# A change to a kernel

A Trainium2 kernel in raw Bass. Each change is traced through the code before it is run; then its result is given, and at the end why.

## The inputs

From the reference program:

~~~python
D_MODEL = 1024
BATCH = 1
SEQ = 1024
DEPTH = 1
SSM_GROUP = 16
SSM_STATE = 64
SSM_WIDTH = D_MODEL // 2
SSM_GROUPS = SSM_WIDTH // SSM_GROUP
HEAD_DIM = 64
ATTN_PATTERNS = ((128, 1), (512, 4), (2048, 16))
N_PATTERNS = len(ATTN_PATTERNS)
HEADS_PER_PATTERN = (D_MODEL // 2) // HEAD_DIM
N_ATTN_HEADS = N_PATTERNS * HEADS_PER_PATTERN
ATTN_WIDTH = N_ATTN_HEADS * HEAD_DIM
ATTN_OUT = HEADS_PER_PATTERN * HEAD_DIM
BLOCK = 128
N_IN = SSM_WIDTH + 3 * ATTN_WIDTH + 2 * D_MODEL
D_FF = 2816
CONV_WIDTH = 3
EPS = 1e-6
kernel_name = "hybrid_s5_dilated_attn_convffn"
_drawn_inputs = setup_inputs
def setup_inputs(seed: int = 0) -> dict:
    key = jax.random.key(seed)
    ks = jax.random.split(key, 24)
    f32 = jnp.float32
    def nrm(k, shape, scale):
        return jax.random.normal(k, shape, f32) * scale
    gp = (DEPTH, SSM_GROUPS, SSM_STATE)
    return {
        'x': nrm(ks[0], (BATCH, SEQ, D_MODEL), 1.0),
        'norm_mix_g': 1.0 + nrm(ks[1], (DEPTH, D_MODEL), 0.02),
        'w_in': nrm(ks[2], (DEPTH, D_MODEL, N_IN), D_MODEL ** -0.5),
        'ssm_lambda_re': -0.5 * jnp.exp(nrm(ks[3], gp, 0.05)),
        'ssm_lambda_im': jnp.broadcast_to(jnp.pi * jnp.arange(SSM_STATE, dtype=f32), gp) + nrm(ks[4], gp, 0.01),
        'ssm_log_dt': jax.random.uniform(ks[5], (DEPTH, SSM_GROUPS), f32, math.log(1e-3), math.log(1e-1)),
        'ssm_b_re': nrm(ks[6], (DEPTH, SSM_GROUPS, SSM_STATE, SSM_GROUP), (2 * SSM_GROUP) ** -0.5),
        'ssm_b_im': nrm(ks[7], (DEPTH, SSM_GROUPS, SSM_STATE, SSM_GROUP), (2 * SSM_GROUP) ** -0.5),
        'ssm_c_re': nrm(ks[8], (DEPTH, SSM_GROUPS, SSM_GROUP, SSM_STATE), SSM_STATE ** -0.5),
        'ssm_c_im': nrm(ks[9], (DEPTH, SSM_GROUPS, SSM_GROUP, SSM_STATE), SSM_STATE ** -0.5),
        'ssm_d': nrm(ks[10], (DEPTH, SSM_WIDTH), 1.0),
        'glu_w_val': nrm(ks[11], (DEPTH, SSM_WIDTH, D_MODEL), SSM_WIDTH ** -0.5),
        'glu_w_gate': nrm(ks[12], (DEPTH, SSM_WIDTH, D_MODEL), SSM_WIDTH ** -0.5),
        'q_norm_g': 1.0 + nrm(ks[13], (DEPTH, HEAD_DIM), 0.02),
        'k_norm_g': 1.0 + nrm(ks[14], (DEPTH, HEAD_DIM), 0.02),
        'w_attn_up': nrm(ks[15], (DEPTH, ATTN_OUT, D_MODEL), ATTN_OUT ** -0.5),
        'w_out': nrm(ks[16], (DEPTH, D_MODEL, D_MODEL), D_MODEL ** -0.5),
        'norm_ffn_g': 1.0 + nrm(ks[17], (DEPTH, D_MODEL), 0.02),
        'ffn_w_gate': nrm(ks[18], (DEPTH, D_MODEL, D_FF), D_MODEL ** -0.5),
        'ffn_w_up': nrm(ks[19], (DEPTH, D_MODEL, D_FF), D_MODEL ** -0.5),
        'ffn_conv_w': nrm(ks[20], (DEPTH, CONV_WIDTH, D_FF), CONV_WIDTH ** -0.5),
        'ffn_conv_b': nrm(ks[21], (DEPTH, D_FF), 0.01),
        'ffn_w_down': nrm(ks[22], (DEPTH, D_FF, D_MODEL), D_FF ** -0.5),
    }
def setup_inputs(seed=0):
    import zlib
    import numpy as np
    out = dict(_drawn_inputs(seed))
    spreads = {}
    factors = {'norm_mix_g': 6.747,
     'ssm_lambda_re': 8.0,
     'ssm_lambda_im': 2.804,
     'ssm_log_dt': 2.904,
     'ssm_b_re': 3.929,
     'ssm_b_im': 3.977,
     'ssm_c_re': 3.93,
     'ssm_c_im': 4.009,
     'q_norm_g': 8.0,
     'k_norm_g': 8.0,
     'norm_ffn_g': 3.701,
     'ffn_conv_b': 8.0}
    for name, (base, spread) in spreads.items():
        noise = np.random.default_rng([zlib.crc32(name.encode()), seed]).standard_normal(out[name].shape)
        drawn = base * np.exp(spread * noise) if base else spread * noise
        out[name] = __import__('jax').numpy.asarray(drawn.astype(out[name].dtype))
    for name, factor in factors.items():
        out[name] = (out[name] * factor).astype(out[name].dtype)
    return out
~~~

## The kernel

This version passes the check below. Parts that the changes do not touch are left out, as marked.

~~~python
from contextlib import ExitStack
import numpy as np
import concourse.bass as bass
from concourse import mybir
F32 = mybir.dt.float32
F32R = mybir.dt.float32r
ALU = mybir.AluOpType
ACT = mybir.ActivationFunctionType
P = 128
T = 1024
D = 1024
KC = D // P
HT = 512
DH = 64
HEADS = 8
HP = HEADS // 2
DIL = (1, 4, 16)
NPAT = len(DIL)
# ... lines 19 to 22 left out
NGROUP = 32
GC = 16
NST = 64
CH = 8
NCH = T // CH
GB = 8
FF = 2816
NF = FF // P
EXP_LN_SET = 6
B_ALOOP, B_AEND, B_U3 = 3, 33, 39
B_E1, B_E2, B_F, B_G, B_D, B_END = 40, 56, 72, 80, 124, 146
GB0_STEPS = (6, 8, 10, 11)
G_E2, G_F, G_G, G_D = 112, 160, 176, 264
class Chain:
    def __init__(self, eng, sem):
        self.eng, self.sem, self.base, self.n = eng, sem, 0, 0
    def link(self, ins):
        self.n += 1
        ins.then_inc(self.sem, 1)
        self.eng.wait_ge(self.sem, self.base + self.n)
    def enter(self, i, per):
        self.start, self.per = self.base + self.n, per
        self.base, self.n = self.start + i * per, 0
    def leave(self, trips):
        assert self.n == self.per, f"steps of one iteration: {self.n}"
        self.base, self.n = self.start + trips * self.per, 0
def bass_hybrid_block(nc, xT, wblocks, wup, masks, consts, gmix, gffn, gqk, lam, bmat, cmat, dsk, cw, smallc, out):
    ctx = ExitStack()
    with ctx:
        def sem(name):
            return ctx.enter_context(nc.semaphore(name))
        def tensors(stack):
            return lambda name, shape, dt=F32: stack.enter_context(nc.sbuf_tensor(name, shape, dt))
# ... lines 56 to 61 left out
        sb = tensors(ctx)
        cst_s = sb("cst_s", [P, 3, P])
        ident, blk_ones, ones = cst_s[:, 0], cst_s[:, 1], cst_s[:, 2]
        small = sb("small", [P, 3])
        sgn, gns, epsc = small[:, 0:1], small[:, 1:2], small[:, 2:3]
        gm = sb("gm", [P, KC])
        gf = sb("gf", [P, KC])
        gq = sb("gq", [P, 2])
        dsk_s = sb("dsk_s", [P, HP])
        cws = sb("cws", [P, NF, 4])
# ... lines 72 to 82 left out
        sb = tensors(h_stack)
        hhi = sb("hhi", [P, KC, T], F32R)
        hlo = sb("hlo", [P, KC, T], F32R)
        with ExitStack() as s:
# ... lines 87 to 90 left out
            vt = sb("vt", [P, T])
            sp = sb("sp", [P, 4, 2, 256])
            ptr = sb("ptr", [P, 2, HT])
# ... lines 94 to 102 stand in the diff
            x0 = sb("x0", [P, KC, T])
            rs0 = sb("rs0", [P, T])
            sb("over_vt", [P, T])
            rt0 = sb("rt0", [P, 2, NGROUP, NCH + 1])
            rtc, rts = rt0[:, 0], rt0[:, 1]
        with ExitStack() as s:
# ... lines 109 to 112 left out
            rn = sb("rn", [P, 2, HT])
            mx = sb("mx", [P, 2])
            negm = sb("negm", [P, 8, 2])
            den = sb("den", [P, 8, 2])
# ... lines 117 to 127 stand in the diff
            gp = sb("gp", [P, GB, CH, GC])
            gg = sb("gg", [P, GB, CH + 1, GC])
# ... lines 130 to 145 left out
            rt = sb("rt", [P, 2, GB, NCH + 1])
# ... lines 147 to 185 left out
        bank = [ctx.enter_context(nc.psum_tensor(f"bank{i}", [P, HT], F32)) for i in range(8)]
        b_proj, b_nb, b_s, b_t, b_o = bank[0:2], bank[2], bank[3:5], bank[5], bank[6:8]
# ... lines 188 to 204 stand in the diff
        zb_out = [sem(f"zb_out{i}") for i in range(2)]
        bc_in, tb_done, gt_done, gp_done = sem("bc_in"), sem("tb_done"), sem("gt_done"), sem("gp_done")
        tr_done, w1_done, kt_done, m_in = (sem(x) for x in ("tr_done", "w1_done", "kt_done", "m_in"))
        u_in, rt_in, v_done, state_done, y_done, y_ev, y_out = (
            sem(x) for x in ("u_in", "rt_in", "v_done", "state_done", "y_done", "y_ev", "y_out"))
        mm_zero = sem("mm_zero")
        y_in, ydu, yg_done, ysplit_hi, ysplit = [sem(f"y_in{i}") for i in range(HP)], sem("ydu"), sem("yg_done"), sem("ysplit_hi"), sem("ysplit")
        sga_done, sgt_done, zb_in, z_done = (sem(x) for x in ("sga_done", "sgt_done", "zb_in", "z_done"))
        zs_hi, zs_lo = sem("zs_hi"), sem("zs_lo")
        t2_done, kt_ev, ln_done = sem("t2_done"), sem("kt_ev"), sem("ln_done")
        xr_in = [sem(f"xr_in{i}") for i in range(2)]
        x1_done, x1_out = sem("x1_done"), sem("x1_out")
        hx_done, hhi_done, h_lo = sem("hx_done"), sem("hhi_done"), sem("h_lo")
        gcopy, cv_done, gelu_done, ff_done, pad_done = (sem(x) for x in ("gcopy", "cv_done", "gelu_done", "ff_done", "pad_done"))
        acc_done = sem("acc_done")
        fs_hi, fs_lo, down_used = sem("fs_hi"), sem("fs_lo"), sem("down_used")
        down_done, x1r_in, out_ready, out_done = sem("down_done"), sem("x1r_in"), sem("out_ready"), sem("out_done")
# ... lines 222 to 227 left out
        def natural(ap, g, h):
            dil = DIL[g]
            v = ap.rearrange("p (i r) -> p r i", r=dil)
            return half(ap, h).rearrange("p (r i) -> p r i", r=1) if dil == 1 else v[:, h * dil // 2:(h + 1) * dil // 2, :]
        def split2(ap, g):
            dil = DIL[g]
            return ap.rearrange("p (r i) -> p r i", r=1 if dil == 1 else dil // 2)
        def keys(g, s):
            return 0 if (g == 0 and s > 0) or (g == 1 and s % 2) else P
        def stage_a(eng, slot, ublock, enter=None, leave=None):
            slot(0, 0, 0, None, None, None)
            with eng.Fori(0, HP - 1) as hp:
                if enter:
                    enter(hp)
                b = B_ALOOP + 10 * hp
                slot(3 * hp + 1, 1, b, 3 * hp, 0, hp)
                slot(3 * hp + 2, 2, b + 3, 3 * hp + 1, 1, hp)
                ublock(hp, b + 6)
                slot(3 * hp + 3, 0, b + 7, 3 * hp + 2, 2, hp)
            if leave:
                leave(HP - 1)
            last = 3 * (HP - 1)
# ... lines 250 to 255 stand in the diff
            def load(n, src, par, cols=1024, first=False):
# ... lines 257 to 268 stand in the diff
            for g in range(NPAT):
                sp_.dma_start(mask[g][:], masks[g, 0]).then_inc(mask_in[g], 16)
            load(2, wblocks[2], 0)
# ... lines 272 to 278 left out
            def load_uu(it):
                for n in range(CH):
                    sp_.dma_start(uu[GC * n:GC * (n + 1)],
                                  u_scr.rearrange("(b g c) (j k) -> j b c g k", g=GB, c=GC, k=NCH)[CH - 1 - n, it]).then_inc(u_in, 16)
# ... lines 283 to 294 left out
            sp_.wait_ge(u_out, 16 * HP + 1)
            load_uu(0)
            load(B_E1 + 2, wup[0], 0, HT)
            sp_.wait_ge(smx_done, 8 * 12)
            sp_.wait_ge(o_out, 16 * HP)
            for q in range(HP - 1):
# ... lines 301 to 309 stand in the diff
                    load_uu(it)
                    sp_.wait_ge(state_done, it)
                    load_rt(it)
                b = B_E1 + 4 * it
                if not last:
                    sp_.wait_ge(gp_done, it + 1)
                    load_bc(it + 1)
                if not first:
                    load(b + 2, wblocks[B_E1 + 2 * it + 1], 0)
                    load(b + 3, wup[2 * it + 1], 1, HT)
                if not last:
                    load(b + 4, wblocks[B_E1 + 2 * it + 2], 0)
                    load(b + 5, wup[2 * it + 2], 1, HT)
                else:
                    load(b + 4, wblocks[48], 0)
                    load(b + 5, wblocks[49], 1)
                for p in range(2):
                    if last and p == 1:
                        sp_.wait_ge(y_done, 2 * HP)
                        for q in range(HP):
                            load_y(q)
                    sp_.wait_ge(zb_done, 4 * it + 2 * p + 4)
                    sp_.dma_start(zb_scr[2 * it + p], zb[:, p, :]).then_inc(zb_out[p], 16)
# ... lines 333 to 347 left out
            for p in range(2):
                sp_.dma_start(xin[:, p, :], xT[p]).then_inc(xr_in[p], 16)
            for m in range(2, KC):
                load(B_F + m, wblocks[64 + m], m % 2)
                sp_.wait_ge(x1_done, 2 * (m - 1) + 4)
                sp_.dma_start(xin[:, m % 2, :], xT[m]).then_inc(xr_in[m % 2], 16)
# ... lines 354 to 369 left out
        def _(pool):
            chain = Chain(pool, pool_c)
            def lo(n, par, cols=1024):
# ... lines 373 to 379 stand in the diff
                pool.wait_ge(bc_in, 32 * (it + 1))
                cr, ci = (x.rearrange("p (b g) n -> p b g n", g=GB)[:, it].unsqueeze(3).broadcast_to([P, GB, CH, GC])
                          for x in (ccr[:], cci[:]))
                b0, b1 = (b_in[:, i].unsqueeze(2).broadcast_to([P, GB, CH, GC]) for i in range(2))
# ... lines 384 to 386 left out
                pool.sem_inc(tb_done, 1)
            def c_table(it, dst, x, y, lo_, n, done):
# ... lines 389 to 394 left out
                pool.sem_inc(done, 1)
# ... lines 396 to 399 left out
            def slot(n, g, b, a, ag, hp):
                par0 = {0: 0, 1: 1, 2: 0}.get(g)
                for j in range(12):
# ... lines 403 to 405 left out
                    if n is not None and j in (3, 5, 7, 9):
                        gi = (j - 3) // 2
                        pool.wait_ge(rn_done, 4 * n + gi + 1)
                        pool.wait_ge(pev, 2 * (b + gi // 2) + gi % 2 + 1)
                        dst = by_residue((qn if gi < 2 else kn)[g][:, :], g, gi % 2)
                        src = rn[:, gi % 2, :].rearrange("p (i r) -> p i r", r=DIL[g])
                        pool.tensor_tensor(dst, dst, src, ALU.mult).then_inc(nrm_done, 1)
                    if a is not None and ag > 0 and j in (10, 11):
# ... lines 414 to 422 stand in the diff
                        tb_table(0)
                    if n is None and j == 4:
                        lo(B_E1 + 1, 1)
                        g_table(0)
                        gp_table(0)
                if a is None:
# ... lines 429 to 439 stand in the diff
                lo(b + 1, 1, HT)
                if not last:
                    pool.wait_ge(kt_done, it + 1)
                    tb_table(it + 1)
                lo(b + 2, 0)
                lo(b + 3, 1, HT)
                if not last:
                    pool.wait_ge(y_done, 2 * it + 2)
                    g_table(it + 1)
                lo(b + 4, 0)
                if not last:
                    gp_table(it + 1)
# ... lines 452 to 464 left out
            pool.sem_inc(z_done, 2)
            with pool.Fori(0, KC) as m:
# ... lines 467 to 470 left out
                for h in range(2):
                    pool.wait_ge(sga_done, 2 * m + h + 3)
# ... lines 473 to 496 left out
        def _(pe):
# ... lines 498 to 509 left out
            def by_chunk(split, base, outs):
                for k in range(KC):
                    pe.wait_ge(split, base + k + 1)
                    for bk, par, h in outs:
# ... lines 514 to 520 stand in the diff
                for h in range(2):
                    m_ = nc.tensor.matmul(bank[h][:], ones, sqk[:, h, :], start=k == 0, stop=k == KC - 1)
                m_.then_inc(ssx_done, 1)
            def ublock(hp, n):
# ... lines 525 to 537 left out
            def slot(n, g, b, a, ag, hp):
                par0 = {0: 0, 1: 1, 2: 0}.get(g)
                for j in range(12):
# ... lines 541 to 607 left out
                    if n is not None and j in (2, 4, 6, 8):
                        gi = (j - 2) // 2
# ... lines 610 to 613 left out
                        else:
                            pe.wait_ge(ln_done, 4 * n + gi)
                        nc.tensor.matmul(b_nb[:], blk_ones, sq[:, gi % 2, :], start=True, stop=True).then_inc(ss_done, 1)
                    if a is not None and j in (9, 11):
                        h = (j - 9) // 2
                        pe.wait_ge(stat_done, 2 * a + h + 1)
                        if h:
                            pe.wait_ge(m_read, 2 * a + 2)
# ... lines 622 to 626 left out
                    if a is not None and j in (10, 11):
                        h = j - 10
                        if h:
                            pe.wait_ge(d_read, 2 * a + 2)
# ... lines 631 to 634 left out
                        last.then_inc(dt_done, 1)
# ... lines 636 to 638 left out
            def tables(it, first=False):
                pe.wait_ge(tb_done, it + 1)
                if not first:
                    pe.wait_ge(y_ev, 2 * it)
                for sub in range(2):
                    for q4 in range(4):
# ... lines 645 to 650 stand in the diff
                        gl = 4 * sub + q4
                        last = nc.tensor.matmul(bank[6 + sub][0:GC, q4 * P:(q4 + 1) * P], tb[:, gl, 0, :],
# ... lines 653 to 664 left out
            def chunk_outputs(it):
# ... lines 666 to 668 left out
                for sub in range(2):
                    for q4 in range(4):
                        gl = 4 * sub + q4
                        ps = bank[4 + sub][:, q4 * P:(q4 + 1) * P]
# ... lines 673 to 676 left out
            def gate(m, par, h, part):
                if part == 0:
                    pe.wait_ge(sg_done, 2 * m + h + 1)
# ... lines 680 to 682 left out
            def up(m, par, h):
                pe.wait_ge(zb_done, 2 * m + h + 1)
                mm3(bank[2 + h][:], par, cols, range(HP), ohi, olo, h, True, True).then_inc(groups, 1)
            def e1(it):
                for p in range(2):
                    m, n = 2 * it + p, B_E1 + 4 * it + 2 * p
                    ready(n)
                    gate(m, 0, 0, 0)
# ... lines 691 to 696 stand in the diff
                    gate(m, 0, 1, 1)
                    if p == 0:
                        chunk_inputs(it)
                    ready(n + 1)
                    up(m, 1, 0)
                    up(m, 1, 1)
            ready(B_E1 + 1)
            gate(1, 1, 0, 0)
# ... lines 705 to 710 stand in the diff
            pe.wait_ge(osplit, HP)
            for p in range(2):
                ready(B_E1 + 2 + p)
                up(p, p, 0)
                up(p, p, 1)
            chunk_outputs(0)
# ... lines 717 to 723 stand in the diff
                for h in range(2):
                    pe.wait_ge(sga_done, 2 * m + h + 1)
                    mm3(bank[h][:], 0, cols, range(KC), hhi, hlo, h, True, True).then_inc(groups, 1)
                ready(n + 1)
                pe.wait_ge(ysplit, HP)
                for w in range(2):
                    for h in range(2):
                        pe.wait_ge(t2_done, 2 * m + h + 1)
                        mm3(bank[2 + 2 * w + h][:], 1, lambda k: (4 * w + k) * P, range(HP), yhi, ylo, h, True, True).then_inc(groups, 1)
# ... lines 733 to 783 left out
        def _(act):
            def exp_ln_set():
# ... lines 786 to 791 stand in the diff
            act.wait_ge(prep_b, 1)
            for n in range(1, 9):
                act.activation(mg[:, n], pr[:, 1], ACT.Exp, scale=float(n))
            act.activation(pr[:, 6], pr[:, 4], ACT.Sin)
            act.activation(pr[:, 7], pr[:, 5], ACT.Sin).then_inc(prep_a, 1)
            exp_ln_set()
            def norm(which, rs, b0, hxb):
                for h in range(2):
                    act.wait_ge(ssx_done, KC + (1 + h if which else 0))
                    chain.link(act.activation(half(rs[:], h), bank[b0 + h][:], ACT.Ln, scale=1.0 / D, bias=epsc))
                    act.activation(half(rs[:], h), half(rs[:], h), ACT.Exp, scale=-0.5).then_inc(rs_done, 1)
# ... lines 803 to 809 stand in the diff
                    act.wait_ge(ssx_done, k - 1)
                act.activation((sq, rn)[k % 2][:].rearrange("p a t -> p (a t)"), x0[:, k, :], ACT.Square).then_inc(xsq_done, 1)
            norm(0, rs0, 0, [hx[:], utmp[:].rearrange("p j k -> p (j k)")])
            def ublock(hp, n):
                pass
            def slot(n, g, b, a, ag, hp):
                for j in range(12):
                    if n is not None and j % 2 and j < 8:
                        gi = j // 2
                        act.wait_ge(groups, 2 * (b + gi // 2) + gi % 2 + 1)
                        if gi >= 2:
                            act.wait_ge(ss_done, 4 * n + gi - 1)
                        act.activation(sq[:, gi % 2, :], b_proj[gi % 2][:], ACT.Square).then_inc(sq_done, 1)
                    if a is not None and 2 <= j < 10:
                        s_ = j - 2
                        act.wait_ge(t_done, 8 * a + s_ + 1)
                        src, dst = (x.rearrange("p (h q) -> p h q", h=2)[:, :, keys(ag, s_):] for x in (b_t[:], ptr[:, s_ % 2, :]))
                        act.activation(dst, src, ACT.Copy).then_inc(tev, 1)
                    if n is not None and j in (2, 4, 6, 8):
                        gi = (j - 2) // 2
                        act.wait_ge(ss_done, 4 * n + gi + 1)
                        if not isinstance(n, int) or n or gi >= 2:
                            act.wait_ge(nrm_done, 4 * n + gi - 1)
                        act.activation(rn[:, gi % 2, :], b_nb[:], ACT.Ln, scale=1.0 / DH, bias=epsc).then_inc(ln_done, 1)
                        act.wait_ge(ln_done, 4 * n + gi + 1)
                        act.activation(rn[:, gi % 2, :], rn[:, gi % 2, :], ACT.Exp, scale=-0.5).then_inc(rn_done, 1)
# ... lines 836 to 842 left out
                    if a is not None and j == 8 and not isinstance(hp, int):
                        act.dma_start(mask[ag][:], masks[ag, hp + 1]).then_inc(mask_in[ag], 16)
# ... lines 845 to 857 stand in the diff
                    act.wait_ge(u_out, 16 * HP + 1)
                else:
                    act.wait_ge(y_out, 16 * CH * it)
                for sub in range(2):
                    act.wait_ge(tr_done, 2 * it + sub + 1)
                    v = bank[4 + sub][:].rearrange("p (g s) -> p g s", s=P)
                    r = slice(4 * sub, 4 * sub + 4)
# ... lines 865 to 885 stand in the diff
                        act.wait_ge(y_done, 2 * it + sub + 1)
                        act.activation(w1p[:, 4 * sub:4 * sub + 4], bank[4 + sub][:].rearrange("p (g s) -> p g s", s=P),
                                       ACT.Copy).then_inc(y_ev, 1)
                    act.wait_ge(y_ev, 2 * it + 2)
                    for i in range(CH):
                        act.dma_start(y_scr.rearrange("(b g c) (i k) -> i b c g k", g=GB, c=GC, k=NCH)[i, it],
                                      w1p[GC * i:GC * (i + 1)]).then_inc(y_out, 16)
            act.sem_inc(sg_done, 2)
# ... lines 894 to 901 stand in the diff
                    act.wait_ge(ysplit, q - 1)
# ... lines 903 to 909 left out
            def e2(m, last=False):
                for h in range(2):
                    act.wait_ge(groups, G_E2 + 6 * m + h + 1)
                    act.wait_ge(z_done, 2 * m + h + 1)
                    act.activation(sg2[:, h, :], bank[h][:], ACT.Sigmoid).then_inc(sga_done, 1)
# ... lines 915 to 935 left out
            with act.Fori(0, NF // 2) as f2:
                for p in range(2):
                    f = 2 * f2 + p
                    for h in range(2):
                        act.wait_ge(groups, G_G + 8 * f2 + 4 * p + h + 1)
                        act.activation(gbuf[:, p, 2 + h * HT:2 + (h + 1) * HT], bank[4 * p + h][:], ACT.Copy).then_inc(gcopy, 1)
# ... lines 942 to 949 left out
        def _(dve):
            V = nc.vector
            chain = Chain(dve, dve_c)
# ... lines 953 to 963 left out
            dve.sem_inc(m_read, 1)
            dve.sem_inc(d_read, 1)
            dve.sem_inc(u_out, 1)
            dve.sem_inc(zb_done, 2)
            dve.sem_inc(t2_done, 2)
            dve.sem_inc(x1_done, 4)
# ... lines 970 to 976 stand in the diff
            c2 = float(np.float32(two_pi - c1))
            big = 1.5 * 2.0 ** 23
            link(TT(pr[:, 1], lr, dt_, ALU.mult))
            link(TT(pr[:, 2], li, dt_, ALU.mult))
# ... lines 981 to 985 left out
            V.tensor_scalar(pr[:, 5], pr[:, 4], 0.5, None, ALU.mult).then_inc(prep_b, 1)
# ... lines 987 to 992 left out
            def cmul(dr, di, ar, ai, br, bi, tmp):
                link(TT(dr, ar, br, ALU.mult))
                link(TT(tmp, ai, bi, ALU.mult))
                link(TT(dr, dr, tmp, ALU.subtract))
                link(TT(di, ai, br, ALU.mult))
                link(TT(tmp, ar, bi, ALU.mult))
                link(TT(di, di, tmp, ALU.add))
            for m in (1, 2, 4):
                b = [x[:, m:m + 1].broadcast_to([P, m, NGROUP]) for x in (er, ei)]
                cmul(er[:, m + 1:2 * m + 1], ei[:, m + 1:2 * m + 1], er[:, 1:m + 1], ei[:, 1:m + 1], *b, pr[:, 8:8 + m])
            V.memset(rtc[:, :, 0], 1.0)
# ... lines 1004 to 1009 stand in the diff
            link(TT(pr[:, 8], lr, lr, ALU.mult))
            link(TT(pr[:, 9], li, li, ALU.mult))
            link(TT(pr[:, 8], pr[:, 8], pr[:, 9], ALU.add))
# ... lines 1013 to 1024 left out
            flat = rtmp[:].rearrange("p a g k -> p (a g k)")
            cmul(*by_n, er[:, 0:CH], ei[:, 0:CH], *b, flat[:, 0:CH * NGROUP].rearrange("p (n g) -> p n g", n=CH))
            link(V.tensor_scalar(cci[:], cci[:], sgn, None, ALU.mult))
# ... lines 1028 to 1033 stand in the diff
                def low(k):
                    dve.wait_ge(hhi_done, KC * which + k + 1)
                    TT(hlo[:, k, :], hxb[k % 2], hhi[:, k, :].bitcast(F32), ALU.subtract).then_inc(h_lo, 1)
                for k in range(KC):
# ... lines 1038 to 1040 left out
                    V.scalar_tensor_tensor(hxb[k % 2], src[:, k, :], gcol[:, k:k + 1], rs[:], ALU.mult, ALU.mult).then_inc(hx_done, 1)
                low(KC - 2)
# ... lines 1043 to 1060 stand in the diff
                    dve.wait_ge(u_out, 16 * hp + 1)
                V.tensor_copy(utmp[:].rearrange("p j k -> p k j")[:, h * NCH // 2:(h + 1) * NCH // 2, :],
                              b_proj[h][:].rearrange("p (k j) -> p k j", j=CH)).then_inc(pev, 1)
            def ublock(hp, n):
                hi(n + 1, 0, need=2 * n)
                for h in range(2):
# ... lines 1067 to 1073 stand in the diff
                    V.tensor_copy(nn, ps).then_inc(m_read, 1)
                    return
# ... lines 1076 to 1083 stand in the diff
                nm, nz = natural(num[:, :], ag, h), natural(run_z[:, :], ag, h)
                dve.wait_ge(pv_done, 8 * a + 4 * h + 4)
                dve.wait_ge(dt_done, 2 * a + h + 1)
                if ag == 0:
                    V.tensor_copy(nm, split2(b_o[h][:], ag))
# ... lines 1089 to 1101 stand in the diff
                    if n is not None and j % 4 == 0:
                        k = j // 4
                        hi(b + k + 1, (par0 + k + 1) % 2, need=2 * (b + k) if a is not None or k else None)
                    if a is not None and j < 2:
                        dve.wait_ge(vt_done, 2 * a + j + 1)
                        V.tensor_copy(vv[ag][:, 4 * j:4 * j + 4, :].rearrange("p c d -> p (c d)"), b_nb[:]).then_inc(vev_done, 1)
                    if a is not None and j < 8:
# ... lines 1109 to 1112 left out
                        dve.sem_inc(waits, 1)
# ... lines 1114 to 1120 left out
                    if n is not None and j % 2:
                        gi = j // 2
                        dve.wait_ge(groups, 2 * (b + gi // 2) + gi % 2 + 1)
                        if gi < 4:
# ... lines 1125 to 1130 stand in the diff
                            V.tensor_copy(by_residue(dst[:, :], g, gi % 2), src).then_inc(pev, 1)
                    if n is None and j == 0:
                        hi(B_E1, 0, need=2 * B_U3)
                    if n is None and j in (2, 4):
# ... lines 1135 to 1142 stand in the diff
                        for i, x in enumerate((negm, den)):
                            last = V.tensor_copy(half(stat[h], i).rearrange("p (s h d) -> p s h d", h=2, d=DH),
                                                 x[:, 4 * h:4 * h + 4, :].unsqueeze(3).broadcast_to([P, 4, 2, DH]))
# ... lines 1146 to 1149 left out
                if n is None:
                    for q in range(HP - 1):
                        dve.wait_ge(o_in[q], 16)
# ... lines 1153 to 1169 stand in the diff
            V.memset(mm_[:], 0.0).then_inc(mm_zero, 1)
            link(V.memset(zz[:, :, 0], 0.0))
            def gated(it, p, block):
                for h in range(2):
                    m = 2 * it + p
                    if h == 0 and (not isinstance(it, int) or it):
                        dve.wait_ge(zb_out[p], 16 * it)
                    dve.wait_ge(sg_done, 2 * m + h + 3)
                    dve.wait_ge(groups, 2 * block + h + 1)
                    TT(half(zb[:, p, :], h), bank[2 + h][:], sg[:, h, :], ALU.mult).then_inc(zb_done, 1)
# ... lines 1180 to 1188 left out
            def scan(it):
# ... lines 1190 to 1194 left out
                TT(wt[:], zz[:], rt[:, 1, :, 0:NCH], ALU.mult).then_inc(state_done, 1)
            def y_du(q):
                dve.wait_ge(y_in[q], 32)
                V.scalar_tensor_tensor(yraw[:, q, :], uraw[:, q, :], dsk_s[:, q:q + 1], yraw[:, q, :], ALU.mult, ALU.add).then_inc(ydu, 1)
            def y_lo(q):
                dve.wait_ge(ysplit_hi, q + 1)
                TT(ylo[:, q, :], gt[:, q % 2, :], yhi[:, q, :].bitcast(F32), ALU.subtract).then_inc(ysplit, 1)
            def e1(it, last=False):
                b = B_E1 + 4 * it
# ... lines 1204 to 1211 stand in the diff
                        y_du(q)
                hi(b + 4, 0, need=2 * (b + 3))
                if last:
                    y_lo(0)
                gated(it, 1, b + 3)
# ... lines 1217 to 1231 left out
            def z_lo(k):
                dve.wait_ge(zs_hi, k + 1)
                TT(hlo[:, k, :], zt[:, k, :], hhi[:, k, :].bitcast(F32), ALU.subtract).then_inc(zs_lo, 1)
# ... lines 1235 to 1282 left out
            def fsplit(idx, j2, c, first=False):
                if not first:
                    dve.wait_ge((down_used, groups)[c], idx + (0, G_D)[c])
                src = ff[:].rearrange("p (a b) t -> p b a t", b=2)[:, c, j2, :]
# ... lines 1287 to 1329 left out
def kernel(**inputs):
# ... lines 1331 to 1343 left out
    for hp in range(HP - 1):
# ... lines 1345 to 1360 left out
    small = np.zeros((P, 3), np.float32)
# ... lines 1362 to 1364 left out
    arrays = {
# ... lines 1366 to 1372 left out
        "gqk": np.stack([np.tile(a[x][0], 2) for x in ("q_norm_g", "k_norm_g")], axis=1),
# ... lines 1374 to 1383 left out
    for name, v in arrays.items():
        v = np.ascontiguousarray(v)
        feed[f"in_{name}"] = v
        aps.append(nc.dram_tensor(f"in_{name}", v.shape, F32, kind="ExternalInput").ap())
    aps.append(nc.dram_tensor("out_t", (KC, P, T), F32, kind="ExternalOutput").ap())
# ... lines 1389 to 1391 left out
~~~

## The check

Each version is built for the chip and then run in the instruction-level simulator with its race detector on. The run must end, and the outputs must be finite and agree with the reference within bounds. A version can fail by a data race, a semaphore race, a deadlock, NaN or inf, wrong values, a read of memory that it has not written, or a refusal by the build. The simulator fills memory that was never written with NaN and refuses most reads of bytes that still belong to an earlier tile. The race detector takes semaphore waits and drains, with what follows from them, as order. Queue order serves between TensorE's matmuls and transposes, except in the row-tile case below; on another engine it does not order a compute instruction's write after an earlier compute instruction's read, whatever the distance. It also counts as data races, when nothing orders them, two engines on one PSUM bank and 32-partition quadrant, reads included; two matmuls from different row tiles of one tiling mode into one bank and quadrant; and two Pool instructions in which different Q7 cores both read or both write the same 16 partitions, the cores being counted from each operand's start partition. A wait on an engine's compute instruction covers its earlier compute instructions. Most reads of SBUF or PSUM bytes last written under another tensor's name are refused, padding included.

## Change 1, to the kernel above

~~~diff
--- before.py
+++ after.py
@@ -94,9 +94,8 @@
             run_n = sb("run_n", [P, T])
             run_z = sb("run_z", [P, T])
             num = sb("num", [P, T])
-            new_n = sb("new_n", [P, HT])
-            ab = sb("ab", [P, 2, HT])
-            t_num = sb("t_num", [P, HT])
+            ab_h0 = sb("ab_h0", [P, 2, HT])
+            t_num = sb("t_num", [P, 2, HT])
             t_z = sb("t_z", [P, HT])
         with ExitStack() as s:
             sb = tensors(s)
@@ -117,11 +116,16 @@
             utmp = sb("utmp", [P, CH, NCH])
             rtmp = sb("rtmp", [P, 2, GB, NCH // 2])
             hx = sb("hx", [P, T])
-            lam_s = sb("lam_s", [P, 3, NGROUP])
-            pr = sb("pr", [P, 12, NGROUP])
-            er = sb("er", [P, 9, NGROUP])
-            ei = sb("ei", [P, 9, NGROUP])
-            mg = sb("mg", [P, 9, NGROUP])
+            with ExitStack() as s_prep:
+                sb = tensors(s_prep)
+                lam_s = sb("lam_s", [P, 3, NGROUP])
+                pr = sb("pr", [P, 12, NGROUP])
+                er = sb("er", [P, 9, NGROUP])
+                ei = sb("ei", [P, 9, NGROUP])
+                mg = sb("mg", [P, 9, NGROUP])
+            with ExitStack() as s_ab:
+                ab_h1 = tensors(s_ab)("ab_h1", [P, 2, HT])
+            ab = (ab_h0, ab_h1)
         with ExitStack() as s:
             sb = tensors(s)
             tb = sb("tb", [P, GB, CH, GC])
@@ -188,17 +192,18 @@
         loaded = [sem(f"loaded{i}") for i in range(2)]
         hi_done, lo_done = sem("hi_done"), sem("lo_done")
         groups = sem("groups")
-        const_in, lam_in, x_in = sem("const_in"), sem("lam_in"), [sem(f"x_in{i}") for i in range(KC)]
+        const_in, cst_in, small_in, lam_in, x_in = sem("const_in"), sem("cst_in"), sem("small_in"), sem("lam_in"), [sem(f"x_in{i}") for i in range(KC)]
         dve_c, act_c, pool_c, waits = sem("dve_c"), sem("act_c"), sem("pool_c"), sem("waits")
         xsq_done, xss_used, rs_done, ssx_done = sem("xsq_done"), sem("xss_used"), sem("rs_done"), sem("ssx_done")
         prep_a, prep_b, h_done = sem("prep_a"), sem("prep_b"), sem("h_done")
-        rt_ready = sem("rt_ready")
+        rt_ready, rot_ready, rot_done = sem("rt_ready"), sem("rot_ready"), sem("rot_done")
         pev, sq_done, ss_done, rn_done, nrm_done = (sem(x) for x in ("pev", "sq_done", "ss_done", "rn_done", "nrm_done"))
         vt_done, vev_done = sem("vt_done"), sem("vev_done")
         s_done, smx_done, exp_done, t_done, tev, pv_done = (sem(x) for x in ("s_done", "smx_done", "exp_done", "t_done", "tev", "pv_done"))
         mask_in = [sem(f"mask_in{g}") for g in range(NPAT)]
         mt_done, dt_done, m_read, d_read, ab_exp, merged, stat_done = (
             sem(x) for x in ("mt_done", "dt_done", "m_read", "d_read", "ab_exp", "merged", "stat_done"))
+        rz_done = sem("rz_done")
         o_ready, o_out, u_out = sem("o_ready"), sem("o_out"), sem("u_out")
         o_in, osplit = [sem(f"o_in{i}") for i in range(HP - 1)], sem("osplit")
         sg_done, zb_done = sem("sg_done"), sem("zb_done")
@@ -250,6 +255,17 @@
             slot(last + 1, 1, B_AEND, last, 0, HP - 1)
             slot(last + 2, 2, B_AEND + 3, last + 1, 1, HP - 1)
             slot(None, None, None, last + 2, 2, HP - 1)
+        def rotations(link, tt, g0, tmp_):
+            ops, m, r = [], 1, slice(g0, g0 + NGROUP // 2)
+            while m < NCH:
+                br, bi = (x[:, r, m:m + 1].broadcast_to([P, NGROUP // 2, m]) for x in (rtc, rts))
+                (dr, ar), (di, ai) = ((x[:, r, m + 1:2 * m + 1], x[:, r, 1:m + 1]) for x in (rtc, rts))
+                tmp = tmp_[:, 0:NGROUP // 2 * m].rearrange("p (g k) -> p g k", k=m)
+                for args in ((dr, ar, br, ALU.mult), (tmp, ai, bi, ALU.mult), (dr, dr, tmp, ALU.subtract),
+                             (di, ai, br, ALU.mult), (tmp, ar, bi, ALU.mult), (di, di, tmp, ALU.add)):
+                    ops.append(lambda args=args: link(tt(*args)))
+                m *= 2
+            return ops
         block = ctx.enter_context(nc.Block())
         @block.sync
         def _(sp_):
@@ -257,12 +273,9 @@
                 if not first:
                     sp_.wait_ge(lo_done, n - 1)
                 sp_.dma_start(raw[par][:, 0:cols], src).then_inc(loaded[par], 16)
-            for k in range(3):
-                sp_.dma_start(x0[:, k, :], xT[k]).then_inc(x_in[k], 16)
             sp_.dma_start(lam_s[:], lam).then_inc(lam_in, 16)
-            for dst, src in ((small, smallc), (cst_s, consts), (gm, gmix), (gf, gffn), (gq, gqk), (dsk_s, dsk), (cws, cw)):
-                sp_.dma_start(dst[:], src).then_inc(const_in, 16)
-            for k in range(3, KC):
+            sp_.dma_start(small[:], smallc).then_inc(small_in, 16)
+            for k in range(KC):
                 sp_.dma_start(x0[:, k, :], xT[k]).then_inc(x_in[k], 16)
             for n in range(2):
                 load(n, wblocks[n], n, first=True)
@@ -301,9 +314,9 @@
                 if q == 2:
                     sp_.wait_ge(osplit, 1)
                 sp_.dma_start(zb[:, q % 2, :], o_scr[q]).then_inc(o_in[q], 16)
-            sp_.wait_ge(dt_done, 24)
+            load(B_E1 + 3, wup[1], 1, HT)
+            sp_.wait_ge(o_ready, 2 * HP)
             load_rt(0)
-            load(B_E1 + 3, wup[1], 1, HT)
             def e1(it, first=False, last=False):
                 if not first:
                     sp_.wait_ge(y_done, 2 * it)
@@ -373,7 +386,13 @@
                 pool.wait_ge(hi_done, n + 1)
                 pool.tensor_tensor(wlo[par][:, 0:cols], raw[par][:, 0:cols], whi[par][:, 0:cols].bitcast(F32),
                                    ALU.subtract).then_inc(lo_done, 1)
+            pool.wait_ge(rot_ready, 1)
+            for op in rotations(chain.link, pool.tensor_tensor, NGROUP // 2, vt[:])[:-6]:
+                op()
             lo(0, 0)
+            for op in rotations(chain.link, pool.tensor_tensor, NGROUP // 2, vt[:])[-6:]:
+                op()
+            pool.sem_inc(rot_done, 1)
             def ublock(hp, n):
                 lo(n + 1, 0)
             def tb_table(it):
@@ -414,9 +433,13 @@
                         h = j - 10
                         nm = natural(num[:, :], ag, h)
                         pool.wait_ge(ab_exp, hpc(hp, ag) + h + 1)
-                        chain.link(pool.tensor_tensor(nm, nm, split2(ab[:, 0, :], ag), ALU.mult))
+                        chain.link(pool.tensor_tensor(nm, nm, split2(ab[h][:, 0, :], ag), ALU.mult))
                         pool.wait_ge(d_read, 2 * a + h + 2)
-                        pool.tensor_tensor(nm, nm, split2(t_num[:, :], ag), ALU.add).then_inc(merged, 1)
+                        pool.tensor_tensor(nm, nm, split2(t_num[:, h, :], ag), ALU.add).then_inc(merged, 1)
+                        if ag == NPAT - 1:
+                            pool.wait_ge(merged, hpc(hp, ag) + h + 3)
+                            pool.wait_ge(rz_done, 2 * hp + h + 1)
+                            pool.tensor_tensor(nm, nm, natural(run_z[:, :], ag, h), ALU.mult).then_inc(o_ready, 1)
                     if n is None and j == 0:
                         lo(B_E1, 0)
                         pool.wait_ge(prep_b, 2)
@@ -429,11 +452,11 @@
                     pool.wait_ge(rt_ready, 1)
                     pool.dma_start(rt_scr, rt0[:]).then_inc(o_out, 16)
                 if n is not None and ag == NPAT - 1:
-                    pool.wait_ge(o_ready, hp + 1)
+                    pool.wait_ge(o_ready, 2 * hp + 2)
                     pool.dma_start(o_scr[hp], num[:]).then_inc(o_out, 16)
             def hpc(hp, ag):
                 return 4 * hp + 2 * (ag - 1)
-            pool.sem_inc(merged, 1)
+            pool.sem_inc(merged, 2)
             stage_a(pool, slot, ublock, lambda hp: chain.enter(hp, 4), chain.leave)
             def e1(it, last=False):
                 b = B_E1 + 4 * it
@@ -514,7 +537,7 @@
                         last = mm3(bk[:], par, cols, [k], hhi, hlo, h, k == 0, k == KC - 1)
                         if k == KC - 1:
                             last.then_inc(groups, 1)
-            pe.wait_ge(const_in, 16 * 7)
+            pe.wait_ge(cst_in, 16)
             for k in range(KC):
                 pe.wait_ge(xsq_done, k + 1)
                 sqk = (sq, rn)[k % 2]
@@ -645,6 +668,7 @@
                         gl = 4 * sub + q4
                         last = nc.tensor.transpose(bank[4 + sub][:, q4 * P:(q4 + 1) * P], tb[:, gl].rearrange("p n c -> p (n c)"), ident)
                     last.then_inc(tr_done, 1)
+            def taps(it):
                 pe.wait_ge(gt_done, it + 1)
                 for sub in range(2):
                     for q4 in range(4):
@@ -691,6 +715,8 @@
                     if p == 0:
                         tables(it)
                     gate(m, 0, 0, 1)
+                    if p == 0:
+                        taps(it)
                     gate(m, 0, 1, 0)
                     if p == 1:
                         chunk_outputs(it)
@@ -705,6 +731,7 @@
             gate(1, 1, 0, 1)
             pe.wait_ge(d_read, 2 * 12 + 1)
             tables(0, first=True)
+            taps(0)
             gate(1, 1, 1, 0)
             gate(1, 1, 1, 1)
             chunk_inputs(0)
@@ -717,7 +744,6 @@
             with pe.Fori(1, 3) as it:
                 e1(it)
             e1(3)
-            pe.wait_ge(sg_done, 2 * KC + 2)
             with pe.Fori(0, KC) as m:
                 n = B_E2 + 2 * m
                 ready(n)
@@ -786,6 +812,9 @@
                 act.add_instruction(mybir.InstLoadActFuncSet(
                     name=nc.get_next_instruction_name(), engine=act.engine, act_func_set_id=EXP_LN_SET))
             chain = Chain(act, act_c)
+            act.dma_start(cst_s[:], consts).then_inc(cst_in, 16)
+            for dst, src in ((gm, gmix), (gq, gqk), (gf, gffn), (dsk_s, dsk), (cws, cw)):
+                act.dma_start(dst[:], src).then_inc(const_in, 16)
             exp_ln_set()
             act.wait_ge(lam_in, 16)
             act.activation(pr[:, 0], lam_s[:, 2], ACT.Exp).then_inc(prep_a, 1)
@@ -803,7 +832,7 @@
                 for k in range(KC):
                     act.wait_ge(hx_done, KC * which + k + 1)
                     act.activation(hhi[:, k, :], hxb[k % 2], ACT.Copy).then_inc(hhi_done, 1)
-            act.wait_ge(const_in, 16 * 7)
+            act.wait_ge(small_in, 16)
             for k in range(KC):
                 act.wait_ge(x_in[k], 16)
                 if k >= 2:
@@ -845,13 +874,13 @@
                     if a is not None and ag and j >= 10:
                         h = j - 10
                         act.wait_ge(m_read, 2 * a + h + 2)
-                        act.activation(ab[:], ab[:], ACT.Exp).then_inc(ab_exp, 1)
+                        act.activation(ab[h][:], ab[h][:], ACT.Exp).then_inc(ab_exp, 1)
             stage_a(act, slot, ublock)
             def sigmoid_b(it, p, h, block):
                 act.wait_ge(groups, 2 * block + h + 1)
                 act.wait_ge(zb_done, 2 * (2 * it + p) + h + 1)
                 act.activation(sg[:, h, :], bank[h][:], ACT.Sigmoid).then_inc(sg_done, 1)
-            def e1(it, first=False):
+            def e1(it, first=False, last=False):
                 if first:
                     for h in range(2):
                         sigmoid_b(it, 0, h, B_E1)
@@ -865,21 +894,25 @@
                     act.activation(w1[:, r], v, ACT.Copy)
                     act.activation(w1p[:, r, 0:NST], v[:, :, NST:], ACT.Copy)
                     act.activation(w1p[:, r, NST:], v[:, :, 0:NST], ACT.Copy, scale=-1.0).then_inc(w1_done, 1)
+                if not first:
+                    sigmoid_b(it, 0, 0, B_E1 + 4 * it)
                 act.wait_ge(kt_done, it + 1)
                 act.activation(kt[:, 0:4], bank[6][0:GC, :].rearrange("p (g s) -> p g s", s=P), ACT.Copy)
                 act.activation(kt[:, 4:8], bank[7][0:GC, :].rearrange("p (g s) -> p g s", s=P), ACT.Copy).then_inc(kt_ev, 1)
+                if not first:
+                    sigmoid_b(it, 0, 1, B_E1 + 4 * it)
                 act.wait_ge(kt_ev, it + 1)
                 if first:
                     act.wait_ge(mm_zero, 1)
                 for n in range(CH):
                     j = CH - 1 - n
                     act.dma_start(mm_[GC * n:GC * (n + 1), :, GC * j:], kt[:, :, 0:P - GC * j]).then_inc(m_in, 16)
-                if not first:
-                    for h in range(2):
-                        sigmoid_b(it, 0, h, B_E1 + 4 * it)
                 block_ = B_E1 + 1 if first else B_E1 + 4 * it + 2
                 for h in range(2):
                     sigmoid_b(it, 1, h, block_)
+                    if last:
+                        act.wait_ge(sg_done, 2 * KC + h + 1)
+                        act.sem_inc(sga_done, 1)
                     if h != int(first):
                         continue
                     for sub in range(2):
@@ -894,8 +927,7 @@
             e1(0, first=True)
             with act.Fori(1, 3) as it:
                 e1(it)
-            e1(3)
-            act.sem_inc(sga_done, 2)
+            e1(3, last=True)
             for q in range(HP):
                 act.wait_ge(ydu, q + 1)
                 if q >= 2:
@@ -970,7 +1002,7 @@
             dve.sem_inc(ff_done, 4)
             dve.wait_ge(lam_in, 16)
             dve.wait_ge(prep_a, 1)
-            dve.wait_ge(const_in, 16 * 7)
+            dve.wait_ge(small_in, 16)
             lr, li, dt_ = lam_s[:, 0], lam_s[:, 1], pr[:, 0]
             two_pi = 2.0 * np.pi
             c1 = 6.28125
@@ -1004,6 +1036,7 @@
             V.memset(rts[:, :, 0], 0.0)
             V.tensor_copy(rtc[:, :, 1], er[:, 8])
             link(V.tensor_copy(rts[:, :, 1], ei[:, 8]))
+            dve.sem_inc(rot_ready, 1)
             for x in (er, ei):
                 link(TT(x[:, 1:], x[:, 1:], mg[:, 1:], ALU.mult))
             V.tensor_copy(mag8[:], mg[:, 8])
@@ -1028,6 +1061,7 @@
             for dst, src, f in ((g_a, er, gns), (g_b, ei, -1.0), (g_c, ei, sgn), (g_d, er, -1.0)):
                 last = V.tensor_scalar(dst[:].rearrange("p g n -> p n g"), src[:], f, None, ALU.mult)
             last.then_inc(prep_b, 1)
+            dve.wait_ge(const_in, 16 * 5)
             link(V.tensor_scalar(gq[:, 0:1], gq[:, 0:1], DH ** -0.5, None, ALU.mult))
             def norm(which, src, gcol, rs, hxb):
                 dve.wait_ge(rs_done, 2 * which + 2)
@@ -1043,18 +1077,7 @@
                 low(KC - 1)
             hi(0, 0)
             norm(0, x0, gm, rs0, [hx[:], utmp[:].rearrange("p j k -> p (j k)")])
-            def rotations():
-                m = 1
-                while m < NCH:
-                    per = min(NGROUP, 1024 // m)
-                    for g0 in range(0, NGROUP, per):
-                        r = slice(g0, g0 + per)
-                        b = [x[:, r, m:m + 1].broadcast_to([P, per, m]) for x in (rtc, rts)]
-                        tmp = flat[:, 0:per * m].rearrange("p (g k) -> p g k", k=m)
-                        yield lambda r=r, b=b, tmp=tmp, m=m: cmul(rtc[:, r, m + 1:2 * m + 1], rts[:, r, m + 1:2 * m + 1],
-                                                                  rtc[:, r, 1:m + 1], rts[:, r, 1:m + 1], *b, tmp)
-                    m *= 2
-            rot = list(rotations())
+            rot = rotations(link, TT, 0, flat)
             def evict_u(hp, n, h):
                 dve.wait_ge(groups, 2 * n + h + 1)
                 if h == 0:
@@ -1067,7 +1090,7 @@
                     evict_u(hp, n, h)
             def merge_max(a, ag, hp, h):
                 dve.wait_ge(mt_done, 2 * a + h + 1)
-                nn, ps, new = natural(run_n[:, :], ag, h), split2(b_nb[:], ag), split2(new_n[:], ag)
+                nn, ps, new = natural(run_n[:, :], ag, h), split2(b_nb[:], ag), split2(t_z[:], ag)
                 if ag == 0:
                     if h == 0:
                         dve.wait_ge(o_out, 16 * (hp + 1))
@@ -1076,8 +1099,8 @@
                 dve.wait_ge(merged, 4 * hp + 2 * (ag - 1) + h + 1)
                 dve.wait_ge(m_read, 2 * a + h + 1)
                 link(TT(new, ps, nn, ALU.min))
-                TT(split2(ab[:, 0, :], ag), new, nn, ALU.subtract)
-                TT(split2(ab[:, 1, :], ag), new, ps, ALU.subtract).then_inc(m_read, 1)
+                TT(split2(ab[h][:, 0, :], ag), new, nn, ALU.subtract)
+                TT(split2(ab[h][:, 1, :], ag), new, ps, ALU.subtract).then_inc(m_read, 1)
                 dve.wait_ge(m_read, 2 * a + h + 2)
                 link(V.tensor_copy(nn, new))
             def merge_sums(a, ag, hp, h):
@@ -1089,13 +1112,13 @@
                     V.tensor_copy(nz, split2(b_t[:], ag)).then_inc(d_read, 1)
                     return
                 dve.wait_ge(ab_exp, 4 * hp + 2 * (ag - 1) + h + 1)
-                TT(t_num[:], b_o[h][:], ab[:, 1, :], ALU.mult)
-                TT(t_z[:], b_t[:], ab[:, 1, :], ALU.mult).then_inc(d_read, 1)
-                link(TT(nz, nz, split2(ab[:, 0, :], ag), ALU.mult))
+                TT(t_num[:, h, :], b_o[h][:], ab[h][:, 1, :], ALU.mult)
+                TT(t_z[:], b_t[:], ab[h][:, 1, :], ALU.mult).then_inc(d_read, 1)
+                link(TT(nz, nz, split2(ab[h][:, 0, :], ag), ALU.mult))
                 dve.wait_ge(d_read, 2 * a + h + 2)
                 link(TT(nz, nz, split2(t_z[:], ag), ALU.add))
                 if ag == NPAT - 1:
-                    link(V.reciprocal(nz, nz))
+                    V.reciprocal(nz, nz).then_inc(rz_done, 1)
             def slot(n, g, b, a, ag, hp):
                 par0 = {0: 0, 1: 1, 2: 0}.get(g)
                 for j in range(12):
@@ -1125,6 +1148,8 @@
                             dve.wait_ge(sq_done, 4 * n + gi + 1)
                         dst = (qn[g], kn[g], vt)[gi // 2]
                         src = b_proj[gi % 2][:].rearrange("p (i r) -> p i r", r=DIL[g])
+                        if gi == 4 and a is None:
+                            dve.wait_ge(rot_done, 1)
                         if gi < 4:
                             V.tensor_scalar(by_residue(dst[:, :], g, gi % 2), src, gq[:, gi // 2:gi // 2 + 1], None, ALU.mult).then_inc(pev, 1)
                         else:
@@ -1135,8 +1160,10 @@
                         evict_u(hp, B_U3, j // 2 - 1)
                     if n is None and j == 4:
                         hi(B_E1 + 1, 1, need=2 * B_E1)
-                    if a is None and rot:
-                        rot.pop(0)()
+                    if a is None:
+                        for _ in range(7 if j < 4 else 2):
+                            if rot:
+                                rot.pop(0)()
                     if a is not None and j in (8, 9):
                         h = j - 8
                         dve.wait_ge(exp_done, 8 * a + 4 * h + 4)
@@ -1153,17 +1180,11 @@
                         link(V.tensor_copy(ohi[:, q, :], zb[:, q % 2, :]))
                         TT(olo[:, q, :], zb[:, q % 2, :], ohi[:, q, :].bitcast(F32), ALU.subtract).then_inc(osplit, 1)
                     hi(B_E1 + 2, 0, HT, need=2 * (B_E1 + 1))
-                if a is not None and ag == NPAT - 1:
-                    for h in range(2):
-                        dve.wait_ge(merged, 4 * hp + 4 + h)
-                        nm, nz = (natural(x[:, :], ag, h) for x in (num, run_z))
-                        last = TT(nm, nm, nz, ALU.mult)
-                    last.then_inc(o_ready, 1)
                 if a is None:
                     assert not rot
                     dve.sem_inc(rt_ready, 1)
-            stage_a(dve, slot, ublock, lambda hp: chain.enter(hp, 42), chain.leave)
-            dve.wait_ge(o_ready, HP)
+            stage_a(dve, slot, ublock, lambda hp: chain.enter(hp, 40), chain.leave)
+            dve.wait_ge(o_ready, 2 * HP)
             link(V.tensor_copy(ohi[:, HP - 1, :], num[:]))
             TT(olo[:, HP - 1, :], num[:], ohi[:, HP - 1, :].bitcast(F32), ALU.subtract).then_inc(osplit, 1)
             dve.wait_ge(osplit, HP)
@@ -1204,8 +1225,8 @@
                 hi(b + 1, 1, HT, need=2 * b)
                 rotate(it)
                 hi(b + 2, 0, need=2 * (b + 1))
+                gated(it, 0, b + 1)
                 scan(it)
-                gated(it, 0, b + 1)
                 hi(b + 3, 1, HT, need=2 * (b + 2))
                 if last:
                     for q in range(HP - 1):
~~~

### Trace

1. The hunks, in order.
   - Buffers: `new_n` goes. `ab` becomes `ab_h0`/`ab_h1`, `t_num` gets two halves, and `ab_h1` takes the place of `lam_s`…`mg`.
   - Semaphores: adds `cst_in`, `small_in`, `rot_ready`, `rot_done`, `rz_done`.
   - `rotations` yields single operations for half of the groups.
   - Sync: constants move to the ACT queue, and `load_rt(0)` waits `o_ready`.
   - Pool: does groups 16–31 with `vt` as scratch, does the last `num` multiply, and seeds `merged` with 2.
   - PE: waits `cst_in`; `taps` is split from `tables`; the `sg_done` wait before E2 is removed.
   - ACT: sigmoids move, `sga_done` is given per half, exps use `ab[h]`.
   - DVE: waits, `t_z` as `new`, `rz_done`, 40 links, `gated` before `scan`.

2. Sizes. After `vt` the old tensors hold 2048+1024+3·1024+512+1024+512+512 = 8704 words. The new ones hold 6144+1024+1024+512 = 8704. `rt0` needs 2·32·129 = 8256. `ab_h1` has 1024 words, against 32·(3+12+27) = 1344 of the prep tensors it replaces, so no space is added.

3. Constants. ACT issues one DMA on `cst_in` and five on `const_in`; DVE waits 16·5 before `gq` and `gm`. `small` is waited for by ACT before `epsc` and by DVE before `sgn`. PE waits `cst_in` before `ones`. Each total equals its number of DMAs. Later users of `cws` and `dsk_s` come behind DVE instructions.

4. Rotations. m runs 1, 2, …, 64: 7 levels of 6 operations, 42 in all. DVE slot 0 can pop 4·7+8·2 = 44, so `assert not rot` holds. At m = 64 the columns are 65:129 and scratch is 16·64 = 1024 words, which fits both `flat` and `vt`. Columns 0 and 1 are written by the linked copy that precedes `rot_ready` and the instructions before it. Every operation is linked, and the halves of the groups are disjoint.

5. Does Pool's early use of `vt` hit the live `x0`? `x0`+`rs0` take 9216 words before `over_vt`. The first stack's tensors before `vt` are left out, but the name `over_vt` and the earlier code's write of `vt` in slot 0 while `rt0` lived match a reserved place. DVE's first write of `vt` (gi = 4, j = 9) waits `rot_done`. Pool finishes its linked rotations before its own `rt_scr` DMA, which also waits `rt_ready`. Pool waits only `hi_done` 1 between, and DVE gives that before `norm`.

6. `merged`. Number merges k = 4hp+2(ag-1)+h. `merge_max` waits k+1; with seed 2, merges 0..k-2 are done. The last of them is the same h, which read `ab[h]` and `t_num[:, h]`. For hp = 0, ag = 1, the waits are 1 and 2, both met by the seed. For hp = 1, ag = 1, h = 0, the wait is 5, so merges 0..2 are done and k = 2 was the last reader of `ab_h0`. DVE's own reads are closed by `d_read` and the link on `nz`.

7. `natural` cuts residues mod 4 for ag = 1 and mod 16 for ag = 2. So the ag = 2, h = 0 multiply reads `num` elements written by the ag = 1, h = 1 add, merge k-1. The old seed made `ab_exp` follow it; the new one does not. Is it still ordered on Pool? Inside the loop Pool first waits `rn_done` 4n+3 at j = 7. ACT gave that after `nrm_done` 4n+1, the count of a Pool multiply issued after that add, and a wait on a compute instruction covers the engine's earlier compute instructions.

8. The final slot has n None, so no `nrm_done`. There `tb_table(0)` runs between the add and the multiply. It ends in `pool.sem_inc(tb_done, 1)`, a sequencer increment on which PE reads `tb`, so its Pool operations must be waited for or drained first. Their three lines are left out, but that wait or drain also covers the add.

9. Final multiply. Pool waits `merged` 4hp+5+h: seed 2 plus merges through 4hp+2+h, exact. `rz_done` 2hp+h+1 is DVE's reciprocal for that h. Between `d_read` and the reciprocal DVE waits on nothing from Pool, so there is no cycle. Pool then waits `o_ready` 2hp+2 and stores; the next ag = 0 write of `run_z` or `num` follows `o_out` 16(hp+1), hp there being its own pair. The last consumer waits 8. Pool links stay 4 per trip; DVE loses two reciprocal links, 42-2 = 40.

10. `t_z` as `new`. Its TT is linked, the two subtractions are covered by `m_read`, and the copy is linked. In `merge_sums` the add reading `t_z` is linked. The two functions never interleave on DVE.

11. `ab_h1` memory. Prep readers on DVE finish under `prep_b` and the following link, ACT's under `prep_a`. Both halves are written before the exp reads. At the other end, `load_rt(0)` waits `o_ready` 8: Pool's last multiply, behind `rz_done` 8 and so behind `dt_done` 24 as well. Could another stage-B tensor (`uu`, `ohi`, `b_in`) lie over `ab_h1` and be written sooner? Those declarations are left out; nothing printed shows an overlap.

12. PE and ACT in e1, it = 1. PE: gate h0 part 0, transposes, part 1, taps, gate h1, inputs, up. ACT: w1 copies, sigmoid h0, kt copies, sigmoid h1, `mm_` DMAs. No PE step before gate h1 needs `m_in`. Taps still follow the `y_ev` wait, and `tb` is rewritten only after `kt_done`.

13. DVE `gated(it, 0)` needs `sg_done` 4it+4 and the up groups of b+1. PE issues those after `chunk_inputs`, without `state_done`. `scan` then feeds `chunk_outputs` at p = 1. ACT's sigmoid for p = 1 waits the zb count that `gated` gives. No cycle forms.

14. E2. `sg_done` is 2+14+1 = 17 after sigmoid(7, 0), which is `2 * KC + h + 1`; the first `sga_done` frees bank 0, and the second (18) frees bank 1. Banks 2–5 follow `ysplit` 4, reached after ACT's e1 evictions; where the last `y_lo` sits against `gated` is left out.

15. `load(B_E1 + 3)` before the wait needs only `lo_done` B_E1+2, which depends on no `rt` data.

16. No printed line yields a fault. The riskiest new access is the ag = 2, h = 0 multiply of `num`, closed by the `rn_done`/`nrm_done` chain and, in the last slot, by the table's completion before `tb_done`. The unseen placement over `ab_h1` remains as residual risk. The forecast is a pass.

Verdict before the run: it passes the check (chance of passing: 77 in 100).

### Result

The version passed the check.

## Why change 1 passed

A near version failed with a data race:

~~~text
RaceCondition: Single-core race (core 0)
WRITE(rt) without proper synchronization with prior op READ(ab_h1) which is Pool instruction #188, but this WRITE is only synchronized with Pool instructions through #174. The current op is SDMA packets on HWDGE queue of SP (qSPDynamicHW) engines 0,1,2,3,4,5,6,7,8,9,10,11,12,13,14,15 (#73 on engine 0).
Prior Instruction I-985 :  PL TensorTensor wait:S[ab_exp]>=16 out=[dt.float32@num_set+8:[[1024, 128], [1, 8], [16, 64]]] in=[dt.float32@num_set+8:[[1024, 128], [1, 8], [16, 64]], dt.float32@ab_h1_set:[[1024, 128], [1, 512]]] op=AluOpType.mult  update:S[pool_c]++1
[cut]
~~~

From that version to this one:

~~~diff
--- before.py
+++ after.py
@@ -315,7 +315,7 @@
                     sp_.wait_ge(osplit, 1)
                 sp_.dma_start(zb[:, q % 2, :], o_scr[q]).then_inc(o_in[q], 16)
-            sp_.wait_ge(dt_done, 24)
+            load(B_E1 + 3, wup[1], 1, HT)
+            sp_.wait_ge(o_ready, 2 * HP)
             load_rt(0)
-            load(B_E1 + 3, wup[1], 1, HT)
             def e1(it, first=False, last=False):
                 if not first:
~~~

The place most likely to break is the reuse of `ab_h1`. `ab` was one tensor in the first stack; the change puts `ab_h1` where the prep tensors were. The near run's message shows that `rt` shares bytes with it, so `load_rt(0)` must follow its last readers.

In the near version the load waits `dt_done` 24, a PE increment. The last merge (hp = 3, ag = 2, h = 1) waits `ab_exp` 4·3+2+1+1 = 16 and then reads `ab[1]` on Pool. That is the named instruction I-985, `wait:S[ab_exp]>=16`, Pool #188. The load was synchronized with Pool only through #174. PE's denominator transpose does not follow that multiply, so nothing orders the write after the read.

This version waits `o_ready` 2·HP = 8, raised by Pool's final multiply. By the check's text a wait on an engine's compute instruction covers its earlier compute instructions, so #188 is covered. That multiply also waits `rz_done` 8, raised by the DVE reciprocal behind the linked `nz` multiply that reads `ab[h][:, 0, :]`, so DVE's read is covered as well. `rz_done` 8 lies behind `dt_done` 24, so the removed wait is still implied. In the kernel before the change, `ab` lay in the other stack, and `dt_done` 24 had no `ab_h1` to protect.

The trace in hindsight. The forecast was right. Step 11 decided it: it asked who last reads `ab_h1` and closed the question with `o_ready` 8 behind `rz_done` 8. Recounts agree: 8704 words, 1024 against 1344, 42 operations against 44 pops, `merged` 4hp+5+h, 40 links, `sg_done` 17.

Step 16 named the `num` multiply as riskiest, while the near version broke at the pair of step 11. Steps 5, 8, 11, 12 and 14 rest partly on left-out lines: the place of `vt`, the wait in the table, the layout over `ab_h1`, PE's waits, the last `y_lo`. The pass settles these for the simulator, including whether another tensor overwrites `ab_h1` too soon. A chip run is not run.

To carry over. When a change moves a tensor into bytes that a later load reuses, list every engine's last read of it, and check that the load's wait follows each of them, not merely the semaphore that guarded the old layout.
